# A change to a kernel

A Trainium2 kernel in raw Bass. Each change is traced through the code before it is run; then its result is given, and at the end why.

## The inputs

From the reference program:

~~~python
D_MODEL = 1024
BATCH = 1
SEQ = 256
DEPTH = 2
HEAD_DIM = 64
GROUP_W = D_MODEL // 4
MIX_W = 4 * GROUP_W
DIFF_HEADS = GROUP_W // HEAD_DIM
DIFF_QK_DIM = HEAD_DIM // 2
CONV_W = GROUP_W
CONV_KERNEL = 31
GMLP_HEADS = GROUP_W // HEAD_DIM
GMLP_W = GROUP_W
CHUNK = 128
FOX_HEADS = GROUP_W // HEAD_DIM
FOX_W = GROUP_W
D_FF = ((8 * D_MODEL // 3 + 127) // 128) * 128
Q_BLOCK = 128
N_MOD = 9
EPS = 1e-6
NEG_INF = -1e30
DIFF_Q0 = 0
DIFF_K0 = DIFF_Q0 + DIFF_HEADS * 2 * DIFF_QK_DIM
DIFF_V0 = DIFF_K0 + DIFF_HEADS * 2 * DIFF_QK_DIM
CONV0 = DIFF_V0 + DIFF_HEADS * HEAD_DIM
GMLP0 = CONV0 + 2 * CONV_W
FOX_Q0 = GMLP0 + 2 * GMLP_W
FOX_K0 = FOX_Q0 + FOX_W
FOX_V0 = FOX_K0 + FOX_W
FOX_F0 = FOX_V0 + FOX_W
IN_COLS = FOX_F0 + FOX_HEADS
DIL_GROUPS = ((128, 1), (512, 4), (2048, 16))
HEADS_PER_DIL_GROUP = 4
N_HEADS_A = HEADS_PER_DIL_GROUP * len(DIL_GROUPS)
N_HEADS_B = 6
N_HEADS_C = 6
N_HEADS = N_HEADS_A + N_HEADS_B + N_HEADS_C
MIX_WIDTH = N_HEADS * HEAD_DIM
def setup_inputs(seed=0):
    out = dict(first_inputs(seed))
    for name, value in second_inputs(seed + 1).items():
        if name != "x":
            out[name + "_2"] = value
    return out
def setup_inputs(seed=0):
    import zlib
    import numpy as np
    out = dict(_drawn_inputs(seed))
    spreads = {}
    factors = {'diff_qk_g': 7.763,
     'diff_out_g': 5.028,
     'conv_b': 7.022,
     'conv_norm_g': 5.49,
     'conv_norm_b': 8.0,
     'gmlp_norm_g': 8.0,
     'gmlp_norm_b': 8.0,
     'gmlp_bs': 3.074,
     'fox_qk_g': 8.0}
    for name, (base, spread) in spreads.items():
        noise = np.random.default_rng([zlib.crc32(name.encode()), seed]).standard_normal(out[name].shape)
        drawn = base * np.exp(spread * noise) if base else spread * noise
        out[name] = jnp.asarray(drawn.astype(out[name].dtype))
    for name, factor in factors.items():
        out[name] = (out[name] * factor).astype(out[name].dtype)
    return out
~~~

## The kernel

This version passes the check below. Parts that the changes do not touch are left out, as marked.

~~~python
from contextlib import ExitStack
import math
import numpy as np
import concourse.bass as bass
from concourse import mybir
F32 = mybir.dt.float32
F32R = mybir.dt.float32r
ALU = mybir.AluOpType
ACT = mybir.ActivationFunctionType
AX = mybir.AxisListType
P = 128
D = 1024
S = 256
L = 2
KT = D // P
# ... lines 16 to 19 left out
NEG = -1e30
# ... lines 21 to 25 left out
SCW = 384
CONV_K = 31
MIXW2 = 24 * 64
R_ADA_B, R_NORM_G, R_CONV_B, R_CONV_G, R_CONV_NB = 0, 72, 96, 98, 100
# ... lines 30 to 39 left out
def constant_tables():
    at, parts = {}, []
    def put(name, a):
        at[name] = sum(p.shape[1] for p in parts)
        parts.append(np.asarray(a, np.float32).reshape(P, -1))
# ... lines 45 to 51 left out
    rot = np.zeros((P, P))
# ... lines 53 to 61 left out
    cos, sin = np.ones((P, S)), np.zeros((P, S))
    for base in (0, 64):
        for half in (0, 8):
# ... lines 65 to 73 left out
    put("window0", by_query(lambda d: (d >= 0) & (d <= 128)))
    put("window1", by_query(lambda d: (d >= 0) & (d % 4 == 0)))
    put("window2", by_query(lambda d: (d >= 0) & (d % 16 == 0)))
    k, q = np.arange(S)[:, None], np.arange(S)[None, :]
# ... lines 78 to 84 stand in the diff
    put("cum_row", r[:, None] == 32 * np.arange(4)[None, :])
    put("one_row", r[:, None] == 32 * np.arange(4)[None, :] + 1)
    put("neg_cum_rows", -(r[:, None] % 32 == 1).astype(np.float32))
    put("one_rows", r[:, None] % 32 == 0)
    init = [0.8 - 0.6 * math.exp(-0.3 * l) for l in range(L)]
    put("lam_init", np.tile([[x, 1 - x] for x in init], (P, 1, 1)).reshape(P, 2 * L))
# ... lines 91 to 99 left out
        self.part, self.layer, self.count = "pre", None, {}
    def layers(self, block):
        for layer in range(L):
# ... lines 103 to 105 left out
        self.layer = None
# ... lines 107 to 109 left out
        self.part, self.count = part, {}
# ... lines 111 to 113 left out
    def step(self, mark=None, sem=None, by=1):
        s = sem or self.own
        self.count[s.name] = self.count.get(s.name, 0) + by
        if mark:
            self.plan.marks[self.part, mark] = (s.name, self.part, self.count[s.name])
        return by
# ... lines 120 to 125 left out
    def at(self, mark=None):
        if mark is None:
            return self._value(self.own.name, self.part, self.count.get(self.own.name, 0))
        if not self.old.marks:
            return 1
        for part in PARTS[PARTS.index(self.part)::-1]:
            if (part, mark) in self.old.marks:
                return self._value(*self.old.marks[part, mark])
        raise KeyError(mark)
    def _chunks(self, phase, n, one, two):
        layer = self.layer or 0
# ... lines 137 to 139 left out
    def freed(self, phase, i, before=False):
# ... lines 141 to 148 left out
TWO = {"z2": 32, "y": 4, "wo": 4, "up": 16, "dn": 16}
# ... lines 150 to 157 left out
FF_PARTS = ((0, 6), (6, 6), (12, 5), (17, 5))
DN_PARTS = ((0, 8), (8, 8), (16, 8), (24, 8))
assert sum(n for _, n in FF_PARTS) == FT
# ... lines 161 to 178 left out
def ada_sums(layer, c):
    return ADA_CHUNKS * layer + c - 1
Z_UNITS = (("ca", (0, 1), 768, False), ("cg", (2, 3), 1024, False), ("dq", (4,), 0, False), ("dk", (5,), 256, False),
# ... lines 182 to 189 stand in the diff
    return (SPLIT_START[phase] + i) % 2
def k_tiles(phase, i):
    if phase in ("f1out", "f2out"):
# ... lines 193 to 205 left out
        self.name, self.kind, self.maps, self.out_tile, self.half = name, kind, maps, out_tile, half
# ... lines 207 to 209 left out
HEADS_TWO = [Head(f"a{j}", "soft", [(4 * g + j, (4 * g + j) // 2, (4 * g + j) // 2, f"window{g}") for g in range(3)],
# ... lines 211 to 215 left out
ARENA = 20480 + 2 * 6 * SCW
def lag(heads, j):
    return 1 if len(heads[j].maps) == 3 else 2
STEPS_AFTER = 3
# ... lines 220 to 231 stand in the diff
    for u, h in enumerate(heads):
# ... lines 233 to 240 stand in the diff
            kind, size = ("four banks", 4) if h.kind == "diff" else ("two banks", 2)
            h.sb = [take(kind, size, f"max {h.name} {m}") for m in range(len(h.maps))]
            h.tp = [take("tp", SLOTS, f"turned {h.name} {min(m, turned - 1)}") for m in range(len(h.maps))]
            h.pb = [take("pb", 2, f"copied {h.name} {m}") for m in range(turned)]
# ... lines 245 to 252 left out
def build(nc, dram, out, at, old):
    plan = Plan()
    with ExitStack() as ctx:
        def sb(name, *shape, dtype=F32):
            return ctx.enter_context(nc.sbuf_tensor(name, [P, *shape], dtype))
        def sem(name):
            return ctx.enter_context(nc.semaphore(name))
        bank = ctx.enter_context(nc.psum_tensor("bank", [P, 8, 512], F32))
# ... lines 261 to 267 left out
        const = sb("const", n_const)
        mod = sb("mod", MOD_TILES)
        der = sb("der", 64)
        cond = sb("cond", KT)
# ... lines 272 to 277 stand in the diff
            assert start + int(np.prod(dims)) <= ARENA
            return nc.alloc_sbuf_tensor_at(name, [P, *dims], dtype=F32R, offset=arena_at + 4 * start)
        def view(start, *dims):
            n = int(np.prod(dims))
            assert start + n <= ARENA
            v = arena[:, start:start + n]
            names = " ".join(f"d{i}" for i in range(len(dims)))
            if len(dims) == 1:
                return v
            return v.rearrange(f"p ({names}) -> p {names}", **{f"d{i}": d for i, d in enumerate(dims[1:], 1)})
# ... lines 288 to 312 left out
        q2 = view(0, 24, S)
        k2 = view(6144, 12, S)
        v2 = view(9216, 2, MIXW2)
        gates = view(12288, 24, S)
        o2 = view(18432, KT, S)
# ... lines 318 to 324 stand in the diff
        ident, ones = tab("ident"), tab("ones")
        norm_total, norm_rstd = bank[:, 4, 0:S], bank[:, 4, S:2 * S]
# ... lines 327 to 329 left out
        vector_done, pool_done = sem("vector_done"), sem("pool_done")
        weights_used = sem("weights_used")
# ... lines 332 to 339 left out
        x_in, tables_in, rows_in = sem("x_in"), sem("tables_in"), sem("rows_in")
        params_in, stored = sem("params_in"), sem("stored")
# ... lines 342 to 348 stand in the diff
        n_rows_total = L * (4 + 1 + 5 + 1 + 1) + 3
        n_params = [0]
# ... lines 351 to 353 left out
        def _(sp):
# ... lines 355 to 360 left out
            def ada_fill(layer, c):
                n = ada_sums(layer, c)
                if (layer, c) == (0, ADA_FIRST):
                    sp.wait_ge(ada_reduced, 3)
                elif (layer, c) == (0, ADA_FIRST + 1):
                    sp.wait_ge(tensor_done, eng.at("first ada 1"))
                else:
                    sp.wait_ge(ada_summed, n - 1)
                sp.sem_inc(passed[2], 1)
# ... lines 370 to 433 left out
            def split(phase, i):
                r, q = slot_of(phase, i), split_slot(phase, i)
                for half, done in enumerate((weights_split, weights_free[r])):
                    k0, n = halves(phase, i)[half]
                    ks = slice(half * 4, half * 4 + n)
                    pool.wait_ge(weights_rounded, eng.split_chunk(phase, i) * 2 + half + 1)
                    pool.tensor_tensor(w_lo[:, q, ks], ring[:, r, k0:k0 + n], w_hi[:, q, ks], ALU.subtract) \
                        .then_inc(done, 1)
# ... lines 442 to 451 left out
        def _(pe):
# ... lines 453 to 456 left out
            pe.sem_inc(weights_used, eng.step(None, weights_used, 4))
            def turn(dst, src, mark=None):
                n = src.shape[0]
                i = pe.transpose(dst, src, ident[0:n, 0:n])
                if mark:
                    i.then_inc(tensor_done, eng.step(mark))
            def terms(out, w, w_lo, x, x_lo, token_major, start, stop):
                for i, (a, b) in enumerate(((w, x), (w, x_lo), (w_lo, x))):
                    if token_major:
                        a, b = b, a
                    last = mm(out, a, b, start=start and i == 0, stop=stop and i == 2)
                return last
            def half_ready(phase, i, half):
                if half == 0:
# ... lines 471 to 477 stand in the diff
                    return (slice(0, 256), slice(c * P, (c + 1) * P)) if token_major \
                        else (slice(c * P, (c + 1) * P), slice(0, S))
# ... lines 480 to 485 stand in the diff
                        for c, k in steps:
                            ws, xs = cols(c)
                            kx, kw = k_tiles(phase, i)[0] + k0 + k, half * 4 + k
                            if first and c == 0:
                                pe.wait_ge(vector_done, eng.at(f"split {first} {kx}"))
                            last = terms(outs[c], w_hi[:, q, kw, ws], w_lo[:, q, kw, ws], hn[:, kx, xs],
                                         hn_lo[:, kx, xs], token_major, kx == 0 and c == 0, kx == KT - 1 and c == 1)
                        last.then_inc(weights_used, eng.step(f"used {phase} {i}" if half else
                                                             f"half used {phase} {i}", weights_used))
            def out_product(phase, chunks, x, outs, done, free, last_x):
                total = sum(k_tiles(phase, i)[1] for i in chunks)
                for i in chunks:
# ... lines 498 to 500 left out
                    for half, (k0, n) in enumerate(halves(phase, i)):
                        half_ready(phase, i, half)
                        for c in range(2):
                            if i == chunks[0] and half == 0:
                                for by, mark in free[c:c + 1]:
                                    pe.wait_ge(by, eng.at(mark))
# ... lines 507 to 575 left out
            last.then_inc(tensor_done, eng.step("first ada 1"))
# ... lines 577 to 579 left out
            def ffn(s, layer):
                for p in range(PAIRS):
                    for r in range(2):
                        b = bank[:, 2 * (p % 2) + r].rearrange("p (c s) -> p c s", c=2)
                        free = ((silu_done, f"{s} hi {p - 2}") if r else (parts_done, f"{s} gated {p - 2}"),)
                        product(s + "in", (2 * p + r,), (b[:, 0], b[:, 1]), first=s if p == r == 0 else None,
                                free=free if p >= 2 else ())
# ... lines 587 to 589 left out
                for g in range(4):
# ... lines 591 to 593 left out
                                if g >= 2 else ((parts_done, f"{s} gated {PAIRS - 2}"),) if g == 0 else (),
                                f"{s} gated {PAIRS - 1}" if g == 0 else None)
# ... lines 596 to 610 stand in the diff
                            qq = slice(0, P) if c0 == 0 else slice(P, S)
                            last = mm(b[:, c0:c1], q[:, qi, qq], k[:, ki, 0:n], start=True, stop=not fox)
                            if fox:
                                last = mm(b[:, c0:c1], fa[:, qi, qq], fb[:, 0:n], start=False, stop=True)
                    last.then_inc(tensor_done, eng.step(f"scores {hd.name} {m}"))
            def turned(hd, q, k, tile):
                if hd.kind == "stick":
# ... lines 618 to 629 stand in the diff
                pe.wait_ge(vector_done, eng.at(f"scaled {hd.name}"))
                for m in range(len(hd.pb)):
                    pb, free = hd.pb[m]
# ... lines 633 to 639 stand in the diff
                    pe.wait_ge(vector_done, eng.at(evacuated))
                b = bank[:, 6 + hd.pair % 2].rearrange("p (a s) -> p a s", a=2)[:, hd.half]
                n = len(hd.ps)
                for m in range(n):
                    pe.wait_ge(scalar_done, eng.at(f"copied {hd.name} {m}"))
# ... lines 645 to 647 left out
                    last = mm(b[:, P:S], v[:, 1, vt * P:(vt + 1) * P], p_[:, S:SCW], start=False, stop=(m == n - 1))
                last.then_inc(tensor_done, eng.step(f"out {hd.name}"))
            def attention(heads, q_of, tile, tt, filler):
                for i in range(len(heads) + STEPS_AFTER):
# ... lines 652 to 657 stand in the diff
                    for j, hd in enumerate(heads):
                        if j + lag(heads, j) + 1 == i:
                            outputs(hd, q_of(hd)[2], tt,
                                    f"heads {heads[0].name} {hd.pair - 2}" if hd.pair >= 2 else None)
            for layer in eng.layers("one"):
# ... lines 663 to 713 left out
                def between(i):
                    if i == 0:
                        pe.wait_ge(vector_done, eng.at("mixed out"))
                    if i == 5:
                        pe.wait_ge(vector_done, eng.at("max d3 1"))
                        for j in range(2):
                            last = mm(bank[:, 0, 0:S], ones, cv[:, j, :], start=(j == 0), stop=(j == 1))
                        last.then_inc(tensor_done, eng.step("conv mean"))
                    if i == 6:
                        pe.wait_ge(scalar_done, eng.at("conv squares"))
                        for j in range(2):
                            last = mm(bank[:, 1, 0:S], ones, cg[:, j, :], start=(j == 0), stop=(j == 1))
                        last.then_inc(tensor_done, eng.step("conv var"))
                    if i == 8:
                        pe.wait_ge(vector_done, eng.at("conv centred"))
                        group_sum("od", "group64", 0)
                attention(HEADS_ONE, lambda hd: (qd, kd, vd) if hd.kind == "diff" else (qf, kf, vf),
                          tile1, turned1, between)
                pe.wait_ge(vector_done, eng.at("heads d0 3"))
                pe.wait_ge(vector_done, eng.at("od normed"))
                pe.wait_ge(scalar_done, eng.at("conv done"))
                for i in range(4):
                    plain_product("o", (i,), mix, (bank[:, 2 * (i % 2), 0:S], bank[:, 2 * (i % 2) + 1, 0:S]), f"o {i}",
                                  free=((vector_done, f"h o {2 * i - 4}"), (vector_done, f"h o {2 * i - 3}"))
                                  if i >= 2 else ())
                norm_sum("f2")
# ... lines 740 to 777 stand in the diff
                    pe.wait_ge(weights_in[s], eng.arrived("y", i))
                    if i == 0:
                        pe.wait_ge(scalar_done, eng.at("z2 out 29"))
# ... lines 781 to 786 stand in the diff
                                last = mm(b[:, c], ring[:, s, k0 + k, c * P:(c + 1) * P], o2[:, k0 + k, :],
                                          start=(k == 0), stop=(k == nk - 1))
                        if br == 1:
                            last.then_inc(tensor_done, eng.step(f"y {i}"))
                    last.then_inc(weights_free[s], 1)
# ... lines 792 to 797 left out
                for i in range(16):
                    b = bank[:, i % 4].rearrange("p (c s) -> p c s", c=2)
                    product("up", (i,), (b[:, 0], b[:, 1]), first=None if i else "up",
                            free=((parts_done, f"up split {i - 4}"),) if i >= 4 else ())
# ... lines 802 to 816 left out
        def _(act):
# ... lines 818 to 877 left out
            def round_to(phase, n):
                for i in range(ahead[0], n + 1):
                    round_chunk(phase, i)
                ahead[0] = max(ahead[0], n + 1)
# ... lines 882 to 928 left out
            def exps(hd, tile):
                st = stat[:, hd.u % 4]
                if hd.kind == "stick":
                    t = tile[:, hd.tp[0][0]]
                    act.wait_ge(tensor_done, eng.at(f"scores {hd.name} 0"))
                    if hd.tp[0][1]:
                        act.wait_ge(done_by(hd.tp[0][1]), eng.at(hd.tp[0][1]))
                    f(t, bank[:, hd.sb[0][0], 0:SCW], ACT.Abs).then_inc(scalar_done, eng.step())
                    act.wait_ge(scalar_done, eng.at())
                    f(t, t, ACT.Exp, scale=-1.0).then_inc(scalar_done, eng.step())
# ... lines 939 to 941 left out
                act.wait_ge(vector_done, eng.at(f"neg {hd.name}"))
                scale = 32 ** -0.5 if hd.kind == "diff" else 1.0
                n = len(hd.maps)
                for m in range(n):
                    b = 6 + (2 * m if hd.kind == "diff" else 0)
                    for j, (c0, c1) in enumerate(((0, P), (P, SCW))):
                        t = tile[:, hd.tp[m][0], c0:c1]
                        f(t, t, ACT.Exp, bias=st[:, b + j:b + j + 1], scale=scale,
                          accum_out=st[:, 10 + 2 * m + j:11 + 2 * m + j]) \
# ... lines 951 to 973 stand in the diff
                    after(i)
            for layer in eng.layers("one"):
# ... lines 976 to 987 left out
                act.wait_ge(weights_used, eng.at("used z 3"))
# ... lines 989 to 1031 left out
                def between(i):
# ... lines 1033 to 1035 left out
                    if i == 6:
# ... lines 1037 to 1040 left out
                        f(rstd[:], rstd[:], ACT.Exp, scale=-0.5).then_inc(scalar_done, eng.step("conv rstd"))
                    if i == 7:
                        act.wait_ge(vector_done, eng.at("heads d0 1"))
                        f(qs[:, 0], od[:].rearrange("p a s -> p (a s)"), ACT.Square) \
                            .then_inc(scalar_done, eng.step("od squares"))
                    if i == 8:
# ... lines 1047 to 1049 left out
                        for j in range(2):
                            f(mix[:, 2 + j, :], cd[:, j, :], ACT.Silu,
                              bias=par[:, R_CONV_NB + j:R_CONV_NB + j + 1],
                              scale=par[:, R_CONV_G + j:R_CONV_G + j + 1]) \
                                .then_inc(scalar_done, eng.step("conv done" if j else None))
# ... lines 1055 to 1057 left out
                norm("f2", 48)
                ffn("f2")
            for layer in eng.layers("two"):
# ... lines 1061 to 1106 stand in the diff
                        g = gates[:, 8 * br + 2 * i:8 * br + 2 * i + 2, :]
                        f(g, g, ACT.Sigmoid).then_inc(scalar_done, eng.step(f"gate {i}" if br == 2 else None))
                ahead[0] = 0
                round_to("up", 1)
                norm("up")
                for i in range(16):
                    act.wait_ge(weights_used, eng.at(f"used up {i}"))
# ... lines 1114 to 1134 left out
        def _(dve):
# ... lines 1136 to 1213 left out
            def ffn(s, gate_at, layer):
# ... lines 1215 to 1233 left out
                for g in range(4):
# ... lines 1235 to 1237 left out
                    for c in range(2):
# ... lines 1239 to 1242 left out
                        else:
                            dve.wait_ge(weights_used, eng.at(f"used {s}out {4 * g + 3}"))
# ... lines 1245 to 1247 left out
            def maxima(hd, tile):
                st = stat[:, hd.u % 4]
                if hd.kind == "stick":
                    t, sp_ = tile[:, hd.tp[0][0]], tile[:, hd.tp[1][0]]
                    if hd.tp[1][1]:
# ... lines 1253 to 1261 stand in the diff
                    dve.sem_inc(passed[1], 1)
                    for j, (c0, c1) in enumerate(((0, P), (P, SCW))):
                        dve.tensor_tensor_reduce(
# ... lines 1265 to 1271 left out
                elif len(hd.maps) == 1:
                    i = ts(st[:, 6:8], st[:, 0:2], -1.0, None, ALU.mult)
                else:
                    i = dve.tensor_reduce(st[:, 6:8], st[:, 0:6].rearrange("p (m j) -> p j m", j=2), AX.X, ALU.max,
# ... lines 1276 to 1287 stand in the diff
                    dve.tensor_reduce(st[:, 8:10], st[:, 10:16].rearrange("p (m j) -> p j m", j=2),
                                      AX.X, ALU.add).then_inc(vector_done, eng.step())
                    dve.wait_ge(vector_done, eng.at())
# ... lines 1291 to 1293 left out
                if hd.kind == "diff":
                    ts(st[:, 12:14], st[:, 12:14], small[:, 4:5], None, ALU.mult).then_inc(vector_done, eng.step())
                    dve.wait_ge(vector_done, eng.at())
                    for j, (c0, c1) in enumerate(((0, P), (P, SCW))):
                        a, b = (tile[:, hd.tp[m][0], c0:c1] for m in range(2))
                        ts(a, a, st[:, 10 + j:11 + j], None, ALU.mult).then_inc(vector_done, eng.step())
# ... lines 1300 to 1308 left out
            def pair_out(heads, i, dst):
# ... lines 1310 to 1314 left out
                for a in range(2):
                    dve.tensor_copy(dst(hd)[64 * a:64 * a + 64], b[64 * a:64 * a + 64, a]) \
                        .then_inc(vector_done, eng.step(f"heads {heads[0].name} {hd.pair}" if a else None))
            tap = [0]
            def conv_taps(n):
                for j in range(tap[0], min(tap[0] + n, CONV_K)):
                    if j:
                        dve.wait_ge(vector_done, eng.at())
                    for i in range(2):
                        w = col(par, O_CW + 2 * j + i)
                        src = yp[:, i, j:j + S]
                        part = bank[:, 7, i * S:(i + 1) * S]
# ... lines 1327 to 1332 left out
            def attention(heads, tile, dst, filler):
                for i in range(len(heads) + STEPS_AFTER):
# ... lines 1335 to 1341 stand in the diff
                            pair_out(heads, j, dst)
                    filler(i)
            for layer in eng.layers("one"):
# ... lines 1345 to 1452 left out
                def between(i):
                    if i == 5:
                        dve.wait_ge(tensor_done, eng.at("conv mean"))
                        for j in range(2):
                            stt(cd[:, j, :], bank[:, 0, 0:S], -1.0 / 256, cv[:, j, :], ALU.mult, ALU.add) \
                                .then_inc(vector_done, eng.step("conv centred" if j else None))
                    if i == 7:
                        dve.wait_ge(scalar_done, eng.at("conv rstd"))
                        for j in range(2):
                            tt(cd[:, j, :], cd[:, j, :], rstd[:], ALU.mult) \
                                .then_inc(vector_done, eng.step("conv normed" if j else None))
                    if i == 9:
                        dve.wait_ge(scalar_done, eng.at("od rstd"))
                        for j in range(2):
                            stt(mix[:, j, :], od[:, j, :], col(der, 38), rr[:, 0, j * S:(j + 1) * S],
                                ALU.mult, ALU.mult).then_inc(vector_done, eng.step("od normed" if j else None))
# ... lines 1469 to 1471 left out
                for i in range(4):
                    for c in range(2):
# ... lines 1474 to 1479 left out
                        stt(h[:, k, :], bank[:, 2 * (i % 2) + c, 0:S], col(mod, 40 + k), h[:, k, :],
                            ALU.mult, ALU.add).then_inc(vector_done, eng.step(f"h o {k}"))
                        take_square(h[:, k, :], "h f2" if k == KT - 1 else None)
                dve.wait_ge(vector_done, eng.at())
# ... lines 1484 to 1489 stand in the diff
                dve.wait_ge(vector_done, eng.at())
# ... lines 1491 to 1521 stand in the diff
                for i in range(4):
                    dve.wait_ge(tensor_done, eng.at(f"y {i}"))
                    dve.wait_ge(scalar_done, eng.at(f"gate {i}"))
                    dst = merged[:, 2 * i:2 * i + 2, :]
                    t = act_tmp[:, 0].rearrange("p (c s) -> p c s", c=2)
                    for br in range(3):
# ... lines 1528 to 1531 left out
                        tt(t if br else dst, b, g, ALU.mult).then_inc(vector_done, eng.step())
                        dve.wait_ge(vector_done, eng.at())
                        if br:
                            tt(dst, dst, t, ALU.add) \
                                .then_inc(vector_done, eng.step(f"merged {i}" if br == 2 else None))
# ... lines 1537 to 1575 left out
def kernel(**inputs):
    import concourse.bacc as bacc
    from concourse.bass_utils import run_bass_kernel_spmd
    table, at = constant_tables()
    arrays = {name: np.ascontiguousarray(inputs[name]) for name in IN_NAMES}
    arrays["constants"] = table
    def program(old):
        nc = bacc.Bacc("TRN2", target_bir_lowering=False, num_devices=1)
        dram = {n: nc.dram_tensor(f"in_{n}", a.shape, mybir.dt.from_np(a.dtype), kind="ExternalInput").ap()
# ... lines 1585 to 1587 left out
    _, counted = program(Plan())
    nc, _ = program(counted)
    r = run_bass_kernel_spmd(nc, [{f"in_{n}": a for n, a in arrays.items()}], core_ids=[0])
    return r.results[0]["out_0"]
~~~

## The check

Each version is built for the chip and then run in the instruction-level simulator with its race detector on. The run must end, and the outputs must be finite and agree with the reference within bounds. A version can fail by a data race, a semaphore race, a deadlock, NaN or inf, wrong values, a read of memory that it has not written, or a refusal by the build. The simulator fills memory that was never written with NaN and refuses most reads of bytes that still belong to an earlier tile.

## Change 1, to the kernel above

~~~diff
--- before.py
+++ after.py
@@ -78,7 +78,7 @@
     before = (k < q).astype(np.float32)
     before = np.concatenate([before[:P, :], before[P:, P:]], axis=1)
     put("before", before)
-    put("before_neg", np.where(before > 0, 0.0, NEG))
+    put("before_neg", np.where(before > 0, 0.0, -2.0 ** 100))
     put("in32", r[:, None] // 32 == np.arange(4)[None, :])
     put("in64", r[:, None] // 64 == np.arange(2)[None, :])
     put("in64_eighth", (r[:, None] // 64 == np.arange(2)[None, :]) * 0.125)
@@ -182,8 +182,12 @@
            ("dv", (6,), 512, True), ("fq", (7,), 1792, False), ("fk", (8,), 2048, False), ("fv", (9,), 2304, True),
            ("gu", (10,), 1280, False), ("gv", (11,), 1536, True))
 FOX_F0 = 2560
-Z2_UNITS = tuple((f"{'qkvgg'[i // 6]}{i if i >= 18 else i % 6}", (2 * i, 2 * i + 1) if i < 2 else (i + 2,),
-                  256 * i, 12 <= i < 18) for i in range(30))
+Z2_ORDER = (0, 6, 1, 7, 2, 8, 3, 9, 4, 10, 12, 13, 14, 15, 16, 5, 11, 17, *range(18, 30))
+ROTARY = Z2_ORDER[:10]
+BEFORE_HEADS = 13
+Z2_UNITS = tuple((i, (2 * p, 2 * p + 1) if p < 2 else (p + 2,), 256 * i, 12 <= i < 18) for p, i in enumerate(Z2_ORDER))
+Z2_BETWEEN = [((BEFORE_HEADS + i, 0), (BEFORE_HEADS + i, 1)) for i in range(15)]
+Z2_BETWEEN += [((p, half),) for p in (28, 29) for half in range(2)]
 def slot_of(phase, i):
     return (START[phase] + i) % RING
 def split_slot(phase, i):
@@ -220,12 +224,13 @@
 SLOTS = 6
 def place_heads(heads):
     n = {"two banks": 0, "four banks": 0, "tp": 0, "pb": 0, "ps": 0}
+    banks = {"two banks": (2, 3), "four banks": (2, 3, 0, 1), "pb": (4, 5)}
     last = {}
     def take(kind, size, frees):
         i = n[kind] % size
         n[kind] += 1
-        if kind in ("two banks", "four banks"):
-            kind, i = "sb", (2, 3, 0, 1)[i]
+        if kind in banks:
+            kind, i = "bank", banks[kind][i]
         before = last.get((kind, i))
         last[kind, i] = frees
         return i, before
@@ -233,8 +238,8 @@
         h.u, h.pair = u, u // 2
         if h.kind == "stick":
             h.sb = [take("two banks", 2, f"sp {h.name}")]
-            h.tp = [take("tp", SLOTS, f"copied {h.name} 0"), take("tp", SLOTS, f"arg {h.name}")]
-            h.pb = [take("pb", 2, f"argm {h.name}")]
+            h.tp = [take("tp", SLOTS, f"sp {h.name}"), take("tp", SLOTS, f"arg {h.name}")]
+            h.pb = [take("pb", 2, f"copied {h.name} 0")]
             h.ps = [take("ps", SLOTS, f"out {h.name}")]
         else:
             turned = 1 if h.kind == "diff" else len(h.maps)
@@ -272,6 +277,7 @@
         norm2 = sb("norm2", 40)
         stat = sb("stat", 4, 16)
         small = sb("small", 64)
+        ident_r, unseen = sb("ident_r", P, dtype=F32R), sb("unseen", P, dtype=F32R)
         arena = sb("arena", ARENA)
         arena_at = nc.sbuf_base - 4 * ARENA
         def rounded(name, start, *dims):
@@ -318,7 +324,7 @@
         merged = view(9216, KT, S)
         up2 = rounded("up2", 0, 32, 2, S)
         tile2, turned2 = view(20480, SLOTS, SCW), view(20480 + SLOTS * SCW, SLOTS, SCW)
-        raw, rot_tmp = view(20480, 2, 2 * S), view(20480 + 4 * S, 2, 2 * S)
+        raw, by_cos = view(20480, 2, 2 * S), view(20480 + 4 * S, 2, S)
         result, result_rows = view(0, KT, S), view(KT * S, 2, D)
         def tab(name, n=P, off=0):
             return const[:, at[name] + off:at[name] + off + n]
@@ -342,7 +348,7 @@
         passed = [sem("tensor_passed"), sem("vector_passed"), sem("sync_passed")]
         def done_by(mark):
             return {"turned": tensor_done, "arg": tensor_done, "out": tensor_done, "copied": scalar_done,
-                    "max": vector_done, "sp": vector_done, "argm": vector_done}[mark.split()[0]]
+                    "max": vector_done, "sp": vector_done, "neg": vector_done}[mark.split()[0]]
         block = ctx.enter_context(nc.Block())
         assert L == 2
         n_rows = [0]
@@ -471,7 +477,7 @@
                     pe.wait_ge(weights_split, eng.split_chunk(phase, i) + 1)
                 else:
                     pe.wait_ge(weights_free[slot_of(phase, i)], eng.freed(phase, i))
-            def product(phase, chunks, outs, token_major=False, free=(), first=None):
+            def product(phase, chunks, outs, token_major=False, free=(), first=None, part=(0, 1)):
                 for by, mark in free:
                     pe.wait_ge(by, eng.at(mark))
                 def cols(c):
@@ -480,6 +486,8 @@
                 for i in chunks:
                     q = split_slot(phase, i)
                     for half, (k0, n) in enumerate(halves(phase, i)):
+                        if half not in part:
+                            continue
                         half_ready(phase, i, half)
                         steps = [(c, k) for k in range(n) for c in range(2)] if first \
                             else [(c, k) for c in range(2) for k in range(n)]
@@ -596,15 +604,22 @@
                     of = ada_chunk(s + "out", g, layer)
                     if of:
                         ada_reduce(*of)
-            def scores(hd, q, k):
+            def stick_scores(b, q, k, qi, ki, stop):
+                mm(b[:, 0:256], k[:, ki, 0:P], q[:, qi, :], start=True, stop=False)
+                mm(b[:, 256:384], k[:, ki, P:S], q[:, qi, P:S], start=False, stop=False)
+                for c0 in (0, 256):
+                    last = mm(b[:, c0:c0 + P], ident_r[:], unseen[:], start=False, stop=stop and c0 > 0)
+                return last
+            def scores(hd, q, k, maps=(0, 1)):
                 for m, (qi, ki, _, _) in enumerate(hd.maps):
+                    if m not in maps:
+                        continue
                     sbk, free = hd.sb[m]
                     if free:
-                        pe.wait_ge(vector_done, eng.at(free))
+                        pe.wait_ge(done_by(free), eng.at(free))
                     b = bank[:, sbk]
                     if hd.kind == "stick":
-                        mm(b[:, 0:256], k[:, ki, 0:P], q[:, qi, :], start=True, stop=True)
-                        last = mm(b[:, 256:384], k[:, ki, P:S], q[:, qi, P:S], start=True, stop=True)
+                        last = stick_scores(b, q, k, qi, ki, True)
                     else:
                         fox = hd.kind == "fox"
                         for c0, c1, n in ((0, P, P), (P, SCW, S)):
@@ -618,12 +633,11 @@
                     (qi, ki, _, _), (pb, free) = hd.maps[0], hd.pb[0]
                     if free:
                         pe.wait_ge(done_by(free), eng.at(free))
-                    b, sp_ = bank[:, 4 + pb], tile[:, hd.tp[1][0], :]
-                    mm(b[:, 0:256], k[:, ki, 0:P], q[:, qi, :], start=True, stop=False)
+                    b, sp_ = bank[:, pb], tile[:, hd.tp[1][0], :]
+                    stick_scores(b, q, k, qi, ki, False)
                     pe.wait_ge(vector_done, eng.at(f"sp {hd.name}"))
                     mm(b[:, 0:256], tab("neg_suffix"), sp_[:, 0:256], start=False, stop=False)
-                    mm(b[:, 128:256], tab("neg_ones"), sp_[:, 256:384], start=False, stop=True)
-                    mm(b[:, 256:384], k[:, ki, P:S], q[:, qi, P:S], start=True, stop=False)
+                    mm(b[:, 128:256], tab("neg_ones"), sp_[:, 256:384], start=False, stop=False)
                     mm(b[:, 256:384], tab("neg_suffix"), sp_[:, 256:384], start=False, stop=True) \
                         .then_inc(tensor_done, eng.step(f"arg {hd.name}"))
                     return
@@ -633,7 +647,7 @@
                     if free:
                         pe.wait_ge(scalar_done, eng.at(free))
                     for j in range(3):
-                        turn(bank[:, 4 + pb, j * P:(j + 1) * P], tile[:, hd.tp[m][0], j * P:(j + 1) * P],
+                        turn(bank[:, pb, j * P:(j + 1) * P], tile[:, hd.tp[m][0], j * P:(j + 1) * P],
                              f"turned {hd.name} {m}" if j == 2 else None)
             def outputs(hd, v, tt, evacuated):
                 if evacuated and hd.half == 0:
@@ -652,6 +666,8 @@
                     if i < len(heads):
                         scores(heads[i], *q_of(heads[i])[:2])
                     filler(i)
+                    if i < len(heads) and len(heads[i].maps) == 3:
+                        scores(heads[i], *q_of(heads[i])[:2], maps=(2,))
                     for j, hd in enumerate(heads):
                         if j + lag(heads, j) == i:
                             turned(hd, *q_of(hd)[:2], tile)
@@ -740,38 +756,36 @@
                 ffn("f2", layer)
             for layer in eng.layers("two"):
                 norm_sum("z2")
-                def z2_unit(i):
-                    name, chunks, _, tm = Z2_UNITS[i]
-                    b = bank[:, i % 4] if i < 18 else bank[:, i % 2]
-                    b = b.rearrange("p (c s) -> p c s", c=2)
-                    free = ()
-                    if 4 <= i:
-                        free = ((scalar_done, f"z2 out {i - 4 if i < 18 else i - 2}"),)
-                    product("z2", chunks, (b[:, 0], b[:, 1]), token_major=tm, free=free,
-                            first="z2" if i == 0 else None)
-                def rotate(i):
-                    pe.wait_ge(scalar_done, eng.at(f"z2 out {i}"))
-                    if i >= 2 and i not in (6, 7):
-                        pe.wait_ge(vector_done, eng.at(f"rotated {i - 2}"))
-                    if i in (6, 7):
-                        pe.wait_ge(vector_done, eng.at(f"rotated {i - 3}"))
-                    mm(bank[:, 5 + i % 2], tab("rotate"), raw[:, i % 2, :], start=True, stop=True) \
-                        .then_inc(tensor_done, eng.step(f"rotary {i}"))
-                for i in range(18):
-                    z2_unit(i)
-                    if 1 <= i <= 12 and (i - 1) not in (5, 11):
-                        rotate(i - 1)
-                pe.wait_ge(vector_done, eng.at("rotated 10"))
-                pe.wait_ge(scalar_done, eng.at("z2 out 17"))
-                for g in range(2):
-                    z2_unit(18 + g)
-                done = [20]
+                def freed_by(p):
+                    i = Z2_UNITS[p][0]
+                    return (vector_done, f"by cos {i}") if i in ROTARY else (scalar_done, f"z2 out {i}")
+                def z2_unit(p, part=(0, 1)):
+                    _, chunks, _, tm = Z2_UNITS[p]
+                    b = (bank[:, p % 4] if p < BEFORE_HEADS else bank[:, p % 2]).rearrange("p (c s) -> p c s", c=2)
+                    before = p - (4 if p <= BEFORE_HEADS else 2)
+                    product("z2", chunks, (b[:, 0], b[:, 1]), token_major=tm, part=part,
+                            free=(freed_by(before),) if before >= 0 and 0 in part else (),
+                            first="z2" if p == 0 else None)
+                def rotate(n):
+                    pe.wait_ge(scalar_done, eng.at(f"z2 out {ROTARY[n]}"))
+                    if n >= 2:
+                        pe.wait_ge(vector_done, eng.at(f"rotated {ROTARY[n - 2]}"))
+                    mm(bank[:, 5 + n % 2], tab("rotate"), raw[:, n % 2, :], start=True, stop=True) \
+                        .then_inc(tensor_done, eng.step(f"rotary {ROTARY[n]}"))
+                for p in range(BEFORE_HEADS):
+                    z2_unit(p)
+                    if 1 <= p <= len(ROTARY):
+                        rotate(p - 1)
+                pe.wait_ge(vector_done, eng.at(f"rotated {ROTARY[-1]}"))
+                pe.wait_ge(scalar_done, eng.at("z2 out 14"))
+                pe.wait_ge(vector_done, eng.at("unseen in parts"))
                 def filler(i):
-                    if done[0] < 30:
-                        z2_unit(done[0])
-                        done[0] += 1
+                    for p, half in Z2_BETWEEN[i]:
+                        z2_unit(p, (half,))
+                    for unit, step in ((15, 5), (16, 9), (5, 11), (11, 11), (17, 13)):
+                        if step == i:
+                            pe.wait_ge(scalar_done, eng.at(f"z2 out {unit}"))
                 attention(HEADS_TWO, lambda hd: (q2, k2, v2), tile2, turned2, filler)
-                pe.wait_ge(vector_done, eng.at("heads a0 7"))
                 y_parts = (("a", 0, 2), ("b", 2, 3), ("c", 5, 3))
                 for i in range(4):
                     s = slot_of("y", i)
@@ -781,6 +795,8 @@
                     if i >= 2:
                         pe.wait_ge(vector_done, eng.at(f"merged {i - 2}"))
                     for br, (_, k0, nk) in enumerate(y_parts):
+                        if i == 0:
+                            pe.wait_ge(vector_done, eng.at(f"heads a0 {(1, 4, 7)[br]}"))
                         b = bank[:, 3 * (i % 2) + br].rearrange("p (c s) -> p c s", c=2)
                         for c in range(2):
                             for k in range(nk):
@@ -951,23 +967,23 @@
                             .then_inc(scalar_done, eng.step(f"exp {hd.name}" if m == n - 1 and j else None))
             def copies(hd, tile, tt):
                 if hd.kind == "stick":
-                    act.wait_ge(vector_done, eng.at(f"argm {hd.name}"))
+                    act.wait_ge(tensor_done, eng.at(f"arg {hd.name}"))
                     if hd.ps[0][1]:
                         act.wait_ge(tensor_done, eng.at(hd.ps[0][1]))
-                    f(tt[:, hd.ps[0][0]], tile[:, hd.tp[0][0]], ACT.Exp) \
+                    f(tt[:, hd.ps[0][0]], bank[:, hd.pb[0][0], 0:SCW], ACT.Exp) \
                         .then_inc(scalar_done, eng.step(f"copied {hd.name} 0"))
                     return
                 for m in range(len(hd.pb)):
                     act.wait_ge(tensor_done, eng.at(f"turned {hd.name} {m}"))
                     if hd.ps[m][1]:
                         act.wait_ge(tensor_done, eng.at(hd.ps[m][1]))
-                    f(tt[:, hd.ps[m][0]], bank[:, 4 + hd.pb[m][0], 0:SCW], ACT.Copy) \
+                    f(tt[:, hd.ps[m][0]], bank[:, hd.pb[m][0], 0:SCW], ACT.Copy) \
                         .then_inc(scalar_done, eng.step(f"copied {hd.name} {m}"))
-            def attention(heads, tile, tt, before, after):
+            def attention(heads, tile, tt, between, after):
                 for i in range(len(heads) + STEPS_AFTER):
-                    before(i)
                     if i < len(heads):
                         exps(heads[i], tile)
+                    between(i)
                     for j, hd in enumerate(heads):
                         if j + lag(heads, j) == i:
                             copies(hd, tile, tt)
@@ -1061,46 +1077,41 @@
                 ahead[0] = 0
                 round_to("z2", 1)
                 norm("z2")
-                for i in range(18):
-                    chunks = Z2_UNITS[i][1]
-                    round_to("z2", chunks[-1] + 1)
+                def copy_out(p):
+                    i, chunks, _, _ = Z2_UNITS[p]
                     act.wait_ge(weights_used, eng.at(f"used z2 {chunks[-1]}"))
-                    b = bank[:, i % 4]
-                    if i in (5, 11):
-                        if i == 5:
-                            for a in range(2):
-                                f(q2[:, 4 * i:4 * i + 4, :].rearrange("p (t a) s -> p t a s", a=2)[:, :, a],
-                                  b.rearrange("p (t s) -> p t s", t=2), ACT.Identity,
-                                  scale=tab("in64_eighth", 1, a)) \
-                                    .then_inc(scalar_done, eng.step(f"z2 out {i}" if a else None))
-                        else:
-                            f(k2[:, 10:12, :], b.rearrange("p (t s) -> p t s", t=2), ACT.Copy) \
-                                .then_inc(scalar_done, eng.step(f"z2 out {i}"))
-                    elif i < 12:
-                        j = i % 2
-                        if i >= 2:
-                            act.wait_ge(vector_done, eng.at(f"rotated {i - 2 if i not in (7,) else i - 3}"))
-                            if i == 6:
-                                act.wait_ge(vector_done, eng.at("rotated 4"))
-                        f(raw[:, j], b, ACT.Copy).then_inc(scalar_done, eng.step(f"z2 out {i}"))
+                    b = bank[:, p % 4] if p < BEFORE_HEADS else bank[:, p % 2]
+                    if i in ROTARY:
+                        if p >= 2:
+                            act.wait_ge(tensor_done, eng.at(f"rotary {ROTARY[p - 2]}"))
+                        f(raw[:, p % 2], b, ACT.Copy).then_inc(scalar_done, eng.step(f"z2 out {i}"))
+                        return
+                    b = b.rearrange("p (t s) -> p t s", t=2)
+                    if i == 5:
+                        for a in range(2):
+                            f(q2[:, 4 * i:4 * i + 4, :].rearrange("p (t a) s -> p t a s", a=2)[:, :, a], b, ACT.Identity,
+                              scale=tab("in64_eighth", 1, a)).then_inc(scalar_done, eng.step(f"z2 out {i}" if a else None))
+                        return
+                    if i == 11:
+                        dst = k2[:, 10:12, :]
+                    elif i < 18:
+                        dst = v2[:, :, 256 * (i - 12):256 * (i - 11)]
                     else:
-                        c = 256 * (i - 12)
-                        f(v2[:, :, c:c + 256], b.rearrange("p (t s) -> p t s", t=2), ACT.Copy) \
-                            .then_inc(scalar_done, eng.step(f"z2 out {i}"))
-                def gate_copy(i):
-                    round_to("z2", min(Z2_UNITS[i][1][-1] + 1, TWO["z2"] - 1))
-                    act.wait_ge(weights_used, eng.at(f"used z2 {Z2_UNITS[i][1][-1]}"))
-                    c = 2 * (i - 18)
-                    f(gates[:, c:c + 2, :], bank[:, i % 2].rearrange("p (t s) -> p t s", t=2), ACT.Copy) \
-                        .then_inc(scalar_done, eng.step(f"z2 out {i}"))
-                for g in range(2):
-                    gate_copy(18 + g)
-                done = [20]
-                def filler(i):
-                    if i and done[0] < 30:
-                        gate_copy(done[0])
-                        done[0] += 1
-                attention(HEADS_TWO, tile2, turned2, filler, lambda i: None)
+                        dst = gates[:, 2 * (i - 18):2 * (i - 17), :]
+                    f(dst, b, ACT.Copy).then_inc(scalar_done, eng.step(f"z2 out {i}"))
+                for p in range(BEFORE_HEADS):
+                    round_to("z2", Z2_UNITS[p][1][-1] + 1)
+                    copy_out(p)
+                def between(i):
+                    if i + 1 < len(Z2_BETWEEN):
+                        p, half = Z2_BETWEEN[i + 1][0]
+                        if half == 0:
+                            round_to("z2", p + 2)
+                def after(i):
+                    p, half = Z2_BETWEEN[i][-1]
+                    if half == 1:
+                        copy_out(p)
+                attention(HEADS_TWO, tile2, turned2, between, after)
                 functions("sigmoid_and_others")
                 for i in range(4):
                     for br in range(3):
@@ -1253,9 +1264,7 @@
                         dve.wait_ge(tensor_done, eng.at(hd.tp[1][1]))
                     dve.wait_ge(scalar_done, eng.at(f"ln {hd.name}"))
                     stt(sp_, bank[:, hd.sb[0][0], 0:SCW], 0.0, t, ALU.max, ALU.add) \
-                        .then_inc(vector_done, eng.step())
-                    dve.wait_ge(vector_done, eng.at())
-                    tt(sp_, sp_, tab("before", SCW), ALU.mult).then_inc(vector_done, eng.step(f"sp {hd.name}"))
+                        .then_inc(vector_done, eng.step(f"sp {hd.name}"))
                     return
                 for m, (_, _, _, mask) in enumerate(hd.maps):
                     dve.wait_ge(tensor_done, eng.at(f"scores {hd.name} {m}"))
@@ -1276,12 +1285,9 @@
                                           negate=True)
                 i.then_inc(vector_done, eng.step(f"neg {hd.name}"))
             def scaling(hd, tile):
+                if hd.kind == "stick":
+                    return
                 st = stat[:, hd.u % 4]
-                if hd.kind == "stick":
-                    dve.wait_ge(tensor_done, eng.at(f"arg {hd.name}"))
-                    tt(tile[:, hd.tp[0][0]], bank[:, 4 + hd.pb[0][0], 0:SCW], tab("before_neg", SCW), ALU.add) \
-                        .then_inc(vector_done, eng.step(f"argm {hd.name}"))
-                    return
                 dve.wait_ge(scalar_done, eng.at(f"exp {hd.name}"))
                 n = len(hd.maps)
                 if n == 3:
@@ -1335,7 +1341,7 @@
                     if i < len(heads):
                         maxima(heads[i], tile)
                     for j, hd in enumerate(heads):
-                        if j + (lag(heads, j) if hd.kind == "stick" else 1) == i:
+                        if j + 1 == i:
                             scaling(hd, tile)
                     for j in range(len(heads)):
                         if j + lag(heads, j) + 1 == i:
@@ -1484,6 +1490,9 @@
                 scale_norm("f2", lambda k: col(der, 16 + k), 48)
                 ffn("f2", 64, layer)
             for layer in eng.layers("two"):
+                if layer == 0:
+                    for dst, src in ((ident_r, "ident"), (unseen, "before_neg")):
+                        dve.tensor_copy(dst[:], tab(src)).then_inc(vector_done, eng.step("unseen in parts"))
                 before = (f"two{layer - 1}", "dn") if layer else (f"one{L - 1}", "f2")
                 eng.alias("seven z2", before[0], f"{before[1]} added 7")
                 eng.alias("h z2", before[0], f"{before[1]} squares 7")
@@ -1491,31 +1500,31 @@
                 scale_norm("z2", lambda k: col(norm2, 8 * layer + k))
                 cosb = tab("cos", S).rearrange("p (o s) -> p o s", o=1).to_broadcast([P, 2, S])
                 sinb = tab("sin", S).rearrange("p (o s) -> p o s", o=1).to_broadcast([P, 2, S])
-                for i in [x for x in range(12) if x not in (5, 11)]:
+                for n, i in enumerate(ROTARY):
                     dve.wait_ge(tensor_done, eng.at(f"rotary {i}"))
-                    a = rot_tmp[:, 0].rearrange("p (c s) -> p c s", c=2)
-                    b = rot_tmp[:, 1].rearrange("p (c s) -> p c s", c=2)
-                    src = raw[:, i % 2].rearrange("p (c s) -> p c s", c=2)
-                    rot = bank[:, 5 + i % 2].rearrange("p (c s) -> p c s", c=2)
+                    src = bank[:, n % 4].rearrange("p (c s) -> p c s", c=2)
+                    rot = bank[:, 5 + n % 2].rearrange("p (c s) -> p c s", c=2)
                     half = i % 6 == 4
-                    n = 1 if half else 2
-                    tt(a[:, 0:n], rot[:, 0:n], sinb[:, 0:n], ALU.mult).then_inc(vector_done, eng.step())
-                    tt(b[:, 0:n], src[:, 0:n], cosb[:, 0:n], ALU.mult).then_inc(vector_done, eng.step())
+                    t = 1 if half else 2
+                    tt(by_cos[:, 0:t], src[:, 0:t], cosb[:, 0:t], ALU.mult) \
+                        .then_inc(vector_done, eng.step(None if half else f"by cos {i}"))
+                    tt(rot[:, 0:t], rot[:, 0:t], sinb[:, 0:t], ALU.mult).then_inc(vector_done, eng.step())
                     dve.wait_ge(vector_done, eng.at())
                     if i < 6:
-                        tt(a[:, 0:n], a[:, 0:n], b[:, 0:n], ALU.add).then_inc(vector_done, eng.step())
-                        if half:
-                            dve.tensor_copy(a[:, 1], src[:, 1]).then_inc(vector_done, eng.step())
+                        dst = q2[:, 4 * i:4 * i + 4, :].rearrange("p (t a) s -> p t a s", a=2)
+                        tt(rot[:, 0:t], rot[:, 0:t], by_cos[:, 0:t], ALU.add).then_inc(vector_done, eng.step())
+                        for m in range(2 if half else 0):
+                            ts(dst[:, 1, m], src[:, 1], tab("in64_eighth", 1, m), None, ALU.mult) \
+                                .then_inc(vector_done, eng.step(f"by cos {i}" if m else None))
                         dve.wait_ge(vector_done, eng.at())
-                        dst = q2[:, 4 * i:4 * i + 4, :].rearrange("p (t a) s -> p t a s", a=2)
                         for m in range(2):
-                            ts(dst[:, :, m], a, tab("in64_eighth", 1, m), None, ALU.mult) \
+                            ts(dst[:, 0:t, m], rot[:, 0:t], tab("in64_eighth", 1, m), None, ALU.mult) \
                                 .then_inc(vector_done, eng.step(f"rotated {i}" if m else None))
                     else:
                         k0 = 2 * (i - 6)
                         if half:
-                            dve.tensor_copy(k2[:, k0 + 1, :], src[:, 1]).then_inc(vector_done, eng.step())
-                        tt(k2[:, k0:k0 + n, :], a[:, 0:n], b[:, 0:n], ALU.add) \
+                            dve.tensor_copy(k2[:, k0 + 1, :], src[:, 1]).then_inc(vector_done, eng.step(f"by cos {i}"))
+                        tt(k2[:, k0:k0 + t, :], rot[:, 0:t], by_cos[:, 0:t], ALU.add) \
                             .then_inc(vector_done, eng.step(f"rotated {i}"))
                     dve.wait_ge(vector_done, eng.at())
                 attention(HEADS_TWO, tile2, lambda hd: o2[:, hd.out_tile, :], lambda i: None)
~~~

### Trace

1. The diff in order.
   - `before_neg` uses -2^100.
   - `Z2_ORDER`, `ROTARY`, `Z2_UNITS` and `Z2_BETWEEN` reorder the z2 units and spread 17 of them over the attention steps.
   - `place_heads` gives real bank numbers (scores 2,3,0,1; `pb` 4,5) and new frees for the stick heads.
   - `ident_r` and `unseen` are new F32R tiles of 128 columns; `rot_tmp` becomes the smaller `by_cos`.
   - `done_by` loses `argm` and gains `neg`; `product` gets `part`.
   - `stick_scores` adds the mask on the tensor engine; three-map heads issue map 2 after the filler.
   - The z2 loop, rotation, filler and y waits on PE change. ACT's `copies`, `attention` and z2 copies change. DVE's stick work, rotation and constants change.

2. Z2 order by hand. Positions 0–9 are units 0,6,1,7,2,8,3,9,4,10; positions 10–12 are 12,13,14; 13–17 are 15,16,5,11,17; 18–29 are themselves. `Z2_BETWEEN` has 15 entries with both halves (p=13..27), then (28,0),(28,1),(29,0),(29,1): 19 entries. With 16 heads (4+6+6) plus `STEPS_AFTER` 3 there are 19 steps, 0..18, so the indexing fits.

3. Bank reuse. p=4 uses bank 0 after `by cos 0`, whose DVE read follows `rotary 0`, which follows ACT's raw copy, so both readers are done. p=12 uses bank 0 after `by cos 4`; the half case puts that mark after the read of `src[:, 1]`. p=13 switches to bank 1 with before=9, also bank 1. p=14 uses bank 0 with before=12, also bank 0. Score banks 2 and 3 held p=10 and 11; `z2 out 14` is a later scalar count than both. Every reuse is covered.

4. Rotation. `rotate(n)` writes bank 5+n%2 after `rotated` of n-2. DVE multiplies `rot` in place, so each in-place instruction has one PSUM tensor input and a 4-byte PSUM write, which the Trainium skill's PSUM page allows. `raw[:, p % 2]` is rewritten only after `rotary` of p-2, its reader now. `by_cos` holds 512 columns from 21504 and is read before the closing own wait. `tile2` overlaps these bytes, but its first writes follow scores, which follow `rotated 10`.

5. Stick mask. `before[:P,:P]` and the third block are the same triangle, and the middle block is all seen, so adding `unseen` at columns 0 and 256 is right. `ident_r.T @ unseen` gives 0 or exactly -2^100. DVE writes both tiles as F32R, and PE waits on `unseen in parts`; layer 1 finds the mark in the earlier part. The first matmul starts the bank; columns 256:384 use start=False. Does that accumulate on old data? The PSUM page says `first_mm` clears the whole bank's bits on the written quadrants, so those columns overwrite. A masked score has max 0 and exp(-|s|)=0, hence sp=0, and its later Exp gives 0. This closes numerically.

6. Slots of the stick heads. t is last read by the sp instruction on DVE; the next ACT write waits `done_by("sp …")`, vector_done. The score bank is freed by the same mark. `pb` is freed by `copied`, on scalar_done. On the printed layout tp[1] follows `turned` or `arg`, both tensor_done. No conflict.

7. Deadlock. At step i PE needs chunk 15+i for unit 13+i. ACT's `between(i-1)` rounds that chunk; chunk 15 is rounded before the heads. Rounding chunk 16+i needs the split slot of chunk 14+i, used by PE at step i-1. ACT's `exps(i)` needs map 2's scores, behind PE's filler(i), which needs only ACT work of earlier steps. Last trips: `between(14)` rounds 30, `between(16)` rounds 31, `after(16)` copies 28, `after(18)` copies 29. No cycle is seen.

8. Late operands. The filler waits for units 15, 16, 5, 11 and 17 at steps 5, 9, 11, 11 and 13; their copies come at ACT steps 0, 1, 2, 3 and 4. Unit 5 (q tiles 20–23) is first used at step 12, and v tiles 6,7 at step 7. The order of b and c heads is left out, but the pair numbers 1, 4, 7 fit it. The y banks 0, 1 are guarded by `z2 out 29`, bank 2 by `heads a0 7`.

9. Gates. `copy_out(p)` writes `gates[:, 2 * (i - 18):2 * (i - 17), :]` on ACT. Later ACT runs `f(g, g, ACT.Sigmoid)` on the same tile, with no wait printed between `attention(...)` and it. What orders the copy before that read? ACT's own waits sit in the stick exps: `act.wait_ge(scalar_done, eng.at())` after Abs. If the c heads are the sticks, the last is at step 15 and covers copies through `after(14)`, so p=27.

10. Units 28 and 29 are copied in `after(16)` and `after(18)`, past every `exps`. Could another wait carry the order? `copies` for head 15 at step 17 waits on `arg c5`, issued by PE at step 17 after the filler; PE has there only waited for `z2 out 27`. `after(18)` waits `used z2 31`, incremented by PE before its step-18 outputs wait on `copied`, so it does not carry `z2 out 28` either. PE waits for `z2 out 29` only in the y loop, which ACT does not await before the sigmoids.

11. So the sigmoids of gates 20–21 (i=2, br=2) and 22–23 (i=3, br=2) read, and overwrite in place, what ACT copies have just written with no completion wait. Before the change the last gate copy ran at step 10, and the later stick waits covered it. ACT is a FIFO, but being issued later does not show that the earlier write is complete: the vector engine page reports a stale same-engine read for a ScalarE accumulator too, and this code itself waits between Abs and Exp on one tile. The body of `functions(...)` is left out; nothing printed shows a wait in it.

12. Remaining places. HEADS_ONE's attention has at most two maps per diff or fox head, so `maps=(0, 1)` covers them. ACT's `between` hook after `exps` only receives what the call on an omitted line passes. `done_by("neg")` has no printed user.

13. Weighing. Banks, masks, slots and progress close. The one open access is the in-place Sigmoid over gates 20–23 after copies that moved to the very end of ACT's attention; the removed distance took their covering waits with it. On the printed lines this is an unordered write and read on every schedule. The forecast is a data race in SBUF at the gates, with the omitted `functions` body the main chance of a pass.

Verdict before the run: it fails with a data race (chance of passing: 42 in 100).

### Result

The version failed with a data race.

~~~text
RaceCondition: Single-core race (core 0)
READ(arena) without proper synchronization with prior op WRITE(arena) which is Activation instruction #864, but this READ is only synchronized with Activation instructions through #863.
Prior Instruction I-20189 : ACT Activation wait:S[weights_used]>=418 out=[dt.float32@arena_set+17408:[[25088, 128], [1, 512]]] in=[dt.float32@bank_set:[[4096, 128], [1, 512]], 0, 1, 0] func=ActivationFunctionType.Copy  update:S[scalar_done]++1
Current Instruction I-20204 : ACT Activation out=[dt.float32@arena_set+17408:[[25088, 128], [1, 512]]] in=[dt.float32@arena_set+17408:[[25088, 128], [1, 512]], 0, 1, 0] func=ActivationFunctionType.Sigmoid  update:S[scalar_done]++1
~~~

## Trying a fix

Steps 9 to 11 found this. Arena offset 17408 is 12288 + 20 * 256, tiles 20 and 21 of `gates`: I-20189 is unit 28's Copy, I-20204 the Sigmoid for i=2, br=2. The repair supplies a wait for `z2 out 29`, which covers both late copies.

~~~diff
--- before.py
+++ after.py
@@ -1113,4 +1113,5 @@
                         copy_out(p)
                 attention(HEADS_TWO, tile2, turned2, between, after)
+                act.wait_ge(scalar_done, eng.at("z2 out 29"))
                 functions("sigmoid_and_others")
                 for i in range(4):
~~~

`after(18)` issues unit 29's copy last in the attention, so its `scalar_done` count includes unit 28 and every earlier ACT copy. The wait stands before `functions` and before any Sigmoid, so no later ACT increment can fill the count. The needed product does not depend on the sigmoids, so no deadlock arises. It adds no storage. The remaining risk is a hidden fault in the y, up or dn work or in layer 1, where banks and arena ranges are reused; a pass is likely. Chance of passing: 84 in 100.

The patched version passed the check.

The pass confirms that the missing completion wait was the fault, and no further fault shows behind it; the patched version was not run on a chip. The patch cures the fault but waits earlier than needed: the sigmoids of i=0 and i=1 do not touch tiles 20 to 23, yet now wait for the last copy. A wait ahead of i=2 would not hold them. No other place to mend shows.

## Why change 1 failed

The code keeps the deciding rule between Abs and Exp: on ACT or DVE, the engine's issue order does not order a write before a later access. Before the change the last gate copy came at step 10, and later waits covered it. Chip harm is not settled: eight sigmoids stand between copy 29 and the reported read, while the Trainium skill's vector engine page measured staleness between consecutive operations.

The trace in hindsight. Steps 9 to 11 decided it and hold. The run of the change settles the doubt over `functions`: it supplied no covering wait. Step 8's first uses, step 9's place for the c heads and step 12's map count for `HEADS_ONE` rested on left-out lines. The patched version's pass supports the closings on banks, mask and progress in the simulator. Tiles 22 and 23, named in step 11, were not reported; the added wait covers them too.

To carry over. When copies move to the end of a loop, check that a wait still covers their completion before the same engine reads or overwrites those bytes; waits that came after the copies, and so covered them, may now come before them.
